# A change to a kernel

A Trainium2 kernel in Tile. Each change is traced through the code before it is run; then its result is given, and at the end why.

## The inputs

From the reference program:

~~~python
D_MODEL = 1024
BATCH = 1
SEQ = 256
DEPTH = 1
CHUNK = 64
N_PREV_CHUNKS = 8
HEAD_DIM = 64
N_HEADS_A = 8
REL_CLIP = 128
N_HEADS_B = 8
N_KV_B = 2
N_IDX_HEADS = 8
IDX_DIM = 64
TOPK_MAX = 256
Q_BLOCK = 128
ROPE_THETA = 500000.0
ROT_DIM = HEAD_DIM // 4
D_FF = 2816
EPS = 1e-6
WIDTH_A = N_HEADS_A * HEAD_DIM
WIDTH_B = N_HEADS_B * HEAD_DIM
WIDTH_KV_B = N_KV_B * HEAD_DIM
SPLIT_SIZES = (WIDTH_A, WIDTH_A, WIDTH_A,
               WIDTH_B, WIDTH_KV_B, WIDTH_KV_B,
               N_IDX_HEADS * IDX_DIM, IDX_DIM,
               N_IDX_HEADS,
               D_MODEL, D_MODEL)
D_IN = sum(SPLIT_SIZES)
DEPTH_2 = 4
N_MIXERS = 3
SB_HEADS = 16
SB_HEAD_DIM = D_MODEL // SB_HEADS
SB_Q_BLOCK = 128
CONV_WIDTH = 3
GLA_HEADS = 4
GLA_DK = D_MODEL // 2
GLA_DV = D_MODEL
GLA_DK_HEAD = GLA_DK // GLA_HEADS
GLA_DV_HEAD = GLA_DV // GLA_HEADS
GLA_GATE_RANK = 16
GLA_GATE_NORMALIZER = 16.0
GLA_CHUNK = 64
D_FF_2 = 4 * D_MODEL
RMS_EPS = 1e-6
_drawn_inputs = setup_inputs
def setup_inputs(seed=0):
    out = dict(first_inputs(seed))
    for name, value in second_inputs(seed + 1).items():
        if name != "x":
            out[name + "_2"] = value
    return out
def setup_inputs(seed=0):
    import zlib
    import numpy as np
    out = dict(_drawn_inputs(seed))
    spreads = {}
    factors = {'n3_g': 3.928, 'gla_b_gate_2': 3.127, 'gla_head_norm_2': 6.81}
    for name, (base, spread) in spreads.items():
        noise = np.random.default_rng([zlib.crc32(name.encode()), seed]).standard_normal(out[name].shape)
        drawn = base * np.exp(spread * noise) if base else spread * noise
        out[name] = __import__('jax').numpy.asarray(drawn.astype(out[name].dtype))
    for name, factor in factors.items():
        out[name] = (out[name] * factor).astype(out[name].dtype)
    return out
~~~

## The kernel

This version passes the check below. Parts that the changes do not touch are left out, as marked.

~~~python
import math
from contextlib import ExitStack
import numpy as np
import concourse.bass as bass
import concourse.tile as tile
from concourse import mybir
from concourse._compat import with_exitstack
F32 = mybir.dt.float32
F32R = mybir.dt.float32r
I32 = mybir.dt.int32
AF = mybir.ActivationFunctionType
OP = mybir.AluOpType
PSUM = bass.MemoryType.PSUM
P = 128
T = 256
KB = 8
D = 1024
FF1 = 2816
EPS = 1e-6
BIG = 1e30
LAT = 0.0
NO_KEY, TAKEN = -3e38, -3.4e38
GLA_SCALE = 128 ** -0.5
V_N1, V_N2, V_N3, V_NF, V_NG, V_CW, V_HN, V_BG = 0, 8, 16, 24, 32, 160, 184, 192
class Stream:
    RAW = 4
    HL = 5
    AHEAD = 3
    def __init__(self, nc, raw, hl, pieces):
        self.nc, self.rawp, self.hlp = nc, raw, hl
        self.pieces = pieces
        self.raw, self.hi, self.lo = {}, {}, {}
        self.loaded = 0
        self.clk, self.ready = 0.0, 0.0
        self.at = {}
        self.mark = 1 << 30
        self.todo = []
        self.half = 0
        self.cur = -1
    def load(self):
        i, h = divmod(self.loaded, 2)
        if i >= len(self.pieces):
            return
        src, (a, b) = self.pieces[i]
        t = self.rawp.tile([P, 1024], F32, name=f"raw{i}_{h}", tag="raw", bufs=self.RAW)
        self.nc.sync.dma_start(t[:, :a // 2 * b].rearrange("p (a b) -> p a b", a=a // 2),
                               src[:, h * a // 2:(h + 1) * a // 2, :])
        self.raw[self.loaded] = t
        self.ready = self.at[self.loaded] = max(self.ready, self.clk + LAT) + 1.5
        self.loaded += 1
    def step(self, eng=None):
        i, h = divmod(self.half, 2)
        if i >= len(self.pieces):
            return
        while self.loaded <= self.half:
            self.load()
        a, b = self.pieces[i][1]
        n = a * b // 2
        if h == 0:
            self.hi[i] = self.hlp.tile([P, 2048], F32R, name=f"hi{i}", tag="hi", bufs=self.HL)
            self.lo[i] = self.hlp.tile([P, 2048], F32R, name=f"lo{i}", tag="lo", bufs=self.HL)
        s = slice(h * n, (h + 1) * n)
        hi, lo, raw = self.hi[i][:, s], self.lo[i][:, s], self.raw.pop(self.half)[:, :n]
        self.nc.scalar.copy(hi, raw)
        self.half += 1
        self.todo.append((lo, raw, hi, eng or self.nc.vector))
    def flush(self):
        for lo, raw, hi, eng in self.todo:
            eng.tensor_sub(lo, raw, hi.bitcast(F32))
            self.load()
        self.todo = []
    def first(self, src, x, done):
        nc = self.nc
        raw = {}
        for q in range(4):
            nc.sync.dma_start(x[:, 2 * q:2 * q + 2, :], src[:, 2 * q:2 * q + 2, :])
            for i in range(2):
                w, (a, b) = self.pieces[i]
                if q % 2 == 0:
                    raw[i, q // 2] = self.rawp.tile([P, 1024], F32, name=f"raw{i}_{q // 2}", tag="raw", bufs=self.RAW)
                t = raw[i, q // 2].rearrange("p (a b) -> p a b", b=256)
                nc.sync.dma_start(t[:, 2 * (q % 2):2 * (q % 2) + 2, :b], w[:, 2 * q:2 * q + 2, :])
        self.hi = {i: self.hlp.tile([P, 2048], F32R, name=f"hi{i}", tag="hi", bufs=self.HL) for i in range(2)}
        self.lo = {i: self.hlp.tile([P, 2048], F32R, name=f"lo{i}", tag="lo", bufs=self.HL) for i in range(2)}
        self.loaded = self.half = 4
        self.clk += 7
        for q in range(4):
            for k in (2 * q, 2 * q + 1):
                done(k)
            for i in range(2):
                w, (a, b) = self.pieces[i]
                step = 1 if q == 0 and i == 0 else 2
                ops = []
                for k in range(2 * q, 2 * q + 2, step):
                    r = raw[i, q // 2].rearrange("p (a b) -> p a b", b=256)[:, k % 4:k % 4 + step, :b]
                    hi, lo = (t[i][:, k * b:(k + step) * b].rearrange("p (a b) -> p a b", b=b)
                              for t in (self.hi, self.lo))
                    nc.scalar.copy(hi, r)
                    ops.append((lo, r, hi))
# ... lines 100 to 103 left out
    def tick(self, eng=None, n=2):
        self.flush()
        full = 2 * (self.cur + 1 + self.AHEAD)
        for _ in range(n if self.half < full - 2 else 1):
            if self.half < min(full, self.mark) and self.at.get(self.half, 1e9) <= self.clk:
                self.step(eng)
    def use(self):
        self.flush()
        self.cur += 1
        i = self.cur
        while self.half < 2 * (i + 1):
            self.step()
            self.flush()
        a, b = self.pieces[i][1]
        hi = self.hi[i][:, :a * b].rearrange("p (a b) -> p a b", a=a)
        lo = self.lo[i][:, :a * b].rearrange("p (a b) -> p a b", a=a)
        return hi, lo
def up_piece(w, c0, n=256):
    return (w[:, c0:c0 + n].rearrange("(k p) c -> p k c", p=P), (KB, n))
def down_piece(w, r0, n=256):
    return (w[r0:r0 + n, :].rearrange("(k p) c -> p k c", p=P), (n // P, D))
class Net:
    def __init__(self, ctx, tc, aps):
        self.tc, self.nc, self.aps = tc, tc.nc, aps
        ep = ctx.enter_context
        self.cp = ep(tc.tile_pool(name="cp", bufs=1))
        self.rawp = ep(tc.tile_pool(name="rawp", bufs=1))
        self.hlp = ep(tc.tile_pool(name="hlp", bufs=1))
        self.xp = ep(tc.tile_pool(name="xp", bufs=1))
        self.tp = ep(tc.tile_pool(name="tp", bufs=1))
        self.ps = ep(tc.tile_pool(name="ps", bufs=1, space=PSUM))
# ... lines 135 to 139 left out
    def nm(self, s):
        self.uid += 1
        return f"{s}_{self.uid}"
    def tmp(self, tag, n=T, dt=F32, bufs=2):
        return self.tp.tile([P, n], dt, name=self.nm(tag), tag=tag, bufs=bufs)
    def stmp(self, tag, n=T, dt=F32, bufs=2):
        return self.sp.tile([P, n], dt, name=self.nm(tag), tag=tag, bufs=bufs)
    def bank(self, other=False):
        tag = "AB"[self.side ^ other]
        return self.ps.tile([P, 512], F32, name=self.nm("bank"), tag=tag, bufs=4)
    def acc_banks(self, other=True):
        return [self.bank(other).rearrange("p (m t) -> p m t", t=T) for _ in range(4)]
    def v2(self, t):
        return t.rearrange("p (m t) -> p m t", t=T)
    def bc(self, s, n=2):
        return s[:, None, :T].to_broadcast([P, n, T])
    def xpair(self, dt=F32R):
        return [self.xp.tile([P, KB, T], dt, name=self.nm(n), tag=n, bufs=2) for n in ("xhi", "xlo")]
    def mm3(self, out, w, wk, x, xk, first, last, skip=False):
        mm = self.nc.tensor.matmul
        mm(out, w[0][wk], x[0][xk], start=first, stop=False, skip_group_check=skip)
        mm(out, w[0][wk], x[1][xk], start=False, stop=False, skip_group_check=skip)
        mm(out, w[1][wk], x[0][xk], start=False, stop=last, skip_group_check=skip)
    def split(self, src, hi, lo, g=None):
        nc = self.nc
        if g is None:
            nc.scalar.copy(hi, src)
            nc.vector.tensor_sub(lo, src, hi.bitcast(F32))
        else:
            nc.scalar.activation(hi, src, AF.Copy, scale=g)
            nc.vector.scalar_tensor_tensor(lo, src, g, hi.bitcast(F32), op0=OP.mult, op1=OP.subtract)
    def up(self, x, evac=None, nblk=2, mid=None):
        w = self.st.use()
        b = self.bank().rearrange("p (m t) -> p m t", t=T)
        for m in range(nblk):
            self.st.tick(n=1 if self.bg else 2)
# ... lines 176 to 187 left out
        return b
    def up_kouter(self, x, n=2, blks=(2, 2), hold=False):
        ws = [self.st.use() for _ in range(n)]
        if hold:
            self.st.mark = self.st.loaded
        bs = [self.bank().rearrange("p (m t) -> p m t", t=T) for _ in range(n)]
        mm = self.nc.tensor.matmul
        for k in range(KB):
            for xi, wis in ((0, (0, 1)), (1, (0,))):
# ... lines 197 to 207 left out
    def step(self, i):
        if self.bg is not None:
            for _ in range(self.bgn[i]):
                next(self.bg, None)
    def up_tok(self, x, n=T, mid=None):
        w = self.st.use()
        b = self.bank().rearrange("p (j c) -> p j c", j=2)
        for j in range(2):
            js = slice(j * P, j * P + P)
            self.st.tick(n=1 if self.bg else 2)
            for k in range(KB):
                for i, (xi, wi) in enumerate(((0, 0), (0, 1), (1, 0))):
                    self.nc.tensor.matmul(b[:, j, :n], x[xi][:, k, js], w[wi][:, k, :n],
                                          start=k == 0 and i == 0, stop=k == KB - 1 and i == 2)
            self.st.clk += 2.6
# ... lines 223 to 227 left out
    def down(self, w, x, acc, first):
        for k in range(2):
            self.st.tick()
            for m in range(KB):
                self.mm3(acc[m // 2][:, m % 2, :], w, (slice(None), k, slice(m * P, m * P + P)), x,
                         (slice(None), k), first and k == 0 and m % 2 == 0, False, skip=True)
            self.st.clk += 2.6
            self.st.flush()
    def down_last(self, wxs, acc, done, first=False, lead=2, mid=None):
        n = len(wxs)
        def part(j, m):
            w, x = wxs[j]
            for k in range(2):
                self.mm3(acc[m // 2][:, m % 2, :], w, (slice(None), k, slice(m * P, m * P + P)), x,
                         (slice(None), k), first and j == 0 and k == 0 and m % 2 == 0,
                         j == n - 1 and k == 1, skip=True)
# ... lines 244 to 247 left out
            for m in (2 * b, 2 * b + 1):
                while ahead < min(KB, m + lead):
                    if mid and ahead == mid[0]:
                        mid[1]()
                    for j in range(n - 1):
                        part(j, ahead)
                    ahead += 1
                part(n - 1, m)
            self.st.clk += 1.3 * n
            done(b, acc[b])
            if b < 2:
                self.st.tick(pool, 1)
            else:
                self.st.flush()
    def sumsq(self, m):
        nc = self.nc
        src = self.h[:, m, :]
        if m == 0:
            self.ss = self.tmp("ss", bufs=1)
        sq = self.tmp("sq", bufs=3) if m else self.ss
        if self.early:
            nc.scalar.activation(sq, src, AF.Square)
        else:
            nc.gpsimd.tensor_mul(sq, src, src)
        if m:
            nc.gpsimd.tensor_add(self.ss, self.ss, sq)
    def rstd(self, cols=False):
        nc = self.nc
        self.st.mark = 1 << 30
        b = self.bank(True)
        nc.tensor.matmul(b[:, :T], self.ones, self.ss, start=True, stop=True)
        n = T
        if cols:
            for j in range(2):
                nc.tensor.matmul(b[:, T + j:T + j + 1], self.ss[:, j * P:j * P + P],
                                 self.ones[:, :1], start=True, stop=True)
            n = T + 2
        l = self.tmp("ln", n=T + 2, bufs=1)
        nc.scalar.activation(l[:, :n], b[:, :n], AF.Ln, scale=1.0 / D, bias=self.eps)
        s = self.tmp("rstd", n=T + 2, bufs=1)
        nc.scalar.activation(s[:, :n], l[:, :n], AF.Exp, scale=-0.5)
        return s
    def tables(self, name):
        if self.table != name:
            self.table = name
            self.nc.scalar.preload_act_table_set(name)
    def end_plain(self, wxs, acc, gnext, update, lead=2):
        xn = self.xpair()
        def done(b, ps):
            ms = (2 * b, 2 * b + 1)
            update(self.h[:, 2 * b:2 * b + 2, :], ps)
            for m in ms:
                self.split(self.h[:, m, :], xn[0][:, m, :], xn[1][:, m, :], gnext(m))
            for m in ms:
                self.sumsq(m)
        self.down_last(wxs, acc, done, lead=lead)
        return xn
    def squares(self, sq, b, src, extra=None, first=None):
        nc = self.nc
        if b >= 2:
            s = sq.pop()
            nc.vector.tensor_add(s, s, sq[0])
            sq[0] = s
        if b == 3:
            nc.vector.tensor_add(s[:, :T], s[:, :T], s[:, T:])
            if extra is not None:
                nc.vector.tensor_add(s[:, :T], s[:, :T], extra)
            sq[0] = s[:, :T]
        if first is not None:
            first()
        if b < 3:
            sq.append(self.tmp("sqw", 2 * T))
            nc.scalar.activation(self.v2(sq[-1]), src, AF.Square)
        else:
            for j in range(2):
                sq.append(self.tmp("sq", bufs=3))
                nc.scalar.activation(sq[-1], src[:, j, :], AF.Square)
    def rms_of(self, sq, eps):
        nc = self.nc
        b = self.bank()
        for i, t in enumerate(sq):
            nc.tensor.matmul(b[:, :T], self.ones, t, start=i == 0, stop=i == 2)
        self.st.clk += 4
        r = self.tmp("rpost", bufs=1)
        nc.scalar.activation(r, b[:, :T], AF.Ln, scale=1.0 / D, bias=eps)
        nc.scalar.activation(r, r, AF.Exp, scale=-0.5)
        return r
    def renew(self, xn, gnext, f, out=None):
        nc = self.nc
        def lo(m):
            nc.vector.scalar_tensor_tensor(xn[1][:, m, :], self.h[:, m, :], gnext(m), xn[0][:, m, :].bitcast(F32),
                                           op0=OP.mult, op1=OP.subtract)
            self.sumsq(m)
        for m in range(KB):
            h = self.h[:, m, :]
            f(m)
            if gnext and m < 1:
                nc.vector.tensor_scalar(xn[0][:, m, :], h, gnext(m), None, op0=OP.mult)
            elif gnext:
                nc.scalar.activation(xn[0][:, m, :], h, AF.Copy, scale=gnext(m))
            if out is not None:
                nc.sync.dma_start(out[:, m, :], h)
            if gnext and m >= 1:
                lo(m - 1)
        if gnext:
            lo(KB - 1)
    def end_norm(self, wxs, acc, gpost, gnext, extra=None, lead=2, out=None, mid=None):
        nc = self.nc
        xn = self.xpair() if gnext else None
        sq = []
        self.tables("natural_log_exp_and_others")
        self.down_last(wxs, acc, lambda b, ps: self.squares(sq, b, ps, extra), lead=lead, mid=mid)
        r = self.rms_of(sq, self.eps if extra is None else 0.0)
        def f(m):
            t = self.tmp("t")
            h = self.h[:, m, :]
            nc.vector.scalar_tensor_tensor(t, acc[m // 2][:, m % 2, :], gpost(m), r, op0=OP.mult, op1=OP.mult)
            nc.vector.tensor_add(h, h, t)
        self.renew(xn, gnext, f, out)
        return xn
    def end_final(self, wxs, acc, update, gnorm, gnext):
        nc = self.nc
        xn = self.xpair() if gnext else None
        sq = []
        self.tables("natural_log_exp_and_others")
        def done(b, ps):
            h = self.h[:, 2 * b:2 * b + 2, :]
            self.squares(sq, b, h, first=lambda: update(h, ps))
        self.down_last(wxs, acc, done)
        r = self.rms_of(sq, self.eps)
        def f(m):
            h = self.h[:, m, :]
            nc.vector.scalar_tensor_tensor(h, h, gnorm(m), r, op0=OP.mult, op1=OP.mult)
        self.renew(xn, gnext, f)
        return xn
    def swiglu(self, x, gnext, gnorm=None):
        nc, st = self.nc, self.st
        NCH = FF1 // T
        sg, p = {}, {}
        def gate(ps):
            g = self.stmp("wide", 2 * T, bufs=3)
            nc.vector.tensor_mul(self.v2(g), ps, self.bc(self.s))
            sg[0] = self.stmp("sg", 2 * T)
            nc.scalar.activation(sg[0], g, AF.Silu)
            nc.gpsimd.tensor_mul(self.v2(sg[0]), self.v2(sg[0]), self.bc(self.s))
        def upp(c):
            p[c] = self.hidden()
            def f(ps):
                u = self.stmp("wide", 2 * T, bufs=3)
                nc.vector.tensor_mul(self.v2(u), ps, self.v2(sg[0]))
                self.split(self.v2(u), *p[c])
            return f
        bs = self.up_kouter(x)
        bs.append(self.up(x))
        self.tables("natural_log_exp_and_others")
        self.s = self.rstd()
        self.tables("silu_and_others")
        gate(bs[0])
        upp(0)(bs[1])
        gate(bs[2])
        acc = self.acc_banks()
# ... lines 409 to 414 left out
        def update(h, ps):
            nc.vector.scalar_tensor_tensor(h, ps, 0.5, h, op0=OP.mult, op1=OP.add)
# ... lines 417 to 420 left out
    def hidden(self):
        return [self.sp.tile([P, 2, T], F32R, name=self.nm("p"), tag="p" + s, bufs=4) for s in ("hi", "lo")]
    def relu2(self, x, gpost, gnext, out=None):
        nc, st = self.nc, self.st
        NCH = 16
        p = {}
        def evac(c):
            p[c] = self.hidden()
            def f(ps):
                r = self.stmp("wide", 2 * T, bufs=3)
                nc.scalar.activation(self.v2(r), ps, AF.Relu)
                q = self.stmp("sg", 2 * T)
                nc.vector.tensor_mul(q, r, r)
                self.split(self.v2(q), *p[c])
            return f
# ... lines 436 to 439 left out
        for c in range(2, NCH):
            self.up(x, evac(c))
            self.down(st.use(), p[c - 2], acc, c == 2)
            if c == 3:
                b = self.bank()
                nc.tensor.matmul(b[:, :T], self.ones, self.ss, start=True, stop=True)
                v = self.stmp("v2")
                nc.vector.tensor_scalar(v, b[:, :T], 1.0 / D, EPS, op0=OP.mult, op1=OP.add)
# ... lines 448 to 451 left out
    def conv(self, x, gpost, gnext):
# ... lines 453 to 455 left out
        def c_ev(j, ps):
            cu[j] = self.stmp("wide", 2 * T, bufs=3)
            nc.vector.tensor_mul(self.v2(cu[j]), ps, self.bc(self.s2))
        def u_ev(j, ps):
            hp[j] = self.sp.tile([P, 2, T + 2], F32, name=self.nm("hp"), tag="hp", bufs=2)
# ... lines 461 to 471 left out
        def b_ev(j, ps):
            t = self.stmp("wide", 2 * T, bufs=3)
            nc.vector.tensor_mul(self.v2(t), ps, self.v2(hp[j]))
            js = slice(2 * j, 2 * j + 2)
            self.split(self.v2(t), y[0][:, js, :], y[1][:, js, :])
        bs = self.up_kouter(x, hold=True)
        self.tables("natural_log_exp_and_others")
        def mid():
            self.s = self.rstd()
            self.s2 = self.stmp("s2")
            nc.vector.tensor_mul(self.s2, self.s[:, :T], self.s[:, :T])
            c_ev(0, bs[0])
            u_ev(0, bs[1])
# ... lines 485 to 496 left out
    def vec(self, base):
        return lambda m: self.vecs[:, base + m:base + m + 1]
    def stick(self, x, gpost, gnext):
        nc, st = self.nc, self.st
        mm = nc.tensor.matmul
        G = 3 * 2 * T
        tri = self.sp.tile([P, P], F32, name=self.nm("tri"), tag="tri")
        ntri = self.sp.tile([P, P], F32R, name=self.nm("ntri"), tag="ntri")
        none = self.sp.tile([P, P], F32R, name=self.nm("none"), tag="none")
        cap = self.sp.tile([P, T], F32, name=self.nm("cap"), tag="cap")
# ... lines 507 to 509 left out
        nc.vector.tensor_copy(ntri, tri)
        nc.vector.tensor_scalar(none, self.ones, -1.0, None, op0=OP.mult)
        nc.gpsimd.memset(cap, BIG)
        nc.gpsimd.affine_select(cap, cap, pattern=[[1, T]], base=0, channel_multiplier=-1,
# ... lines 514 to 518 left out
        def qk(j, b, d, c):
            d[j] = self.sp.tile([P, 2, T], F32, name=self.nm("qk"), tag="q" if d is q else "k", bufs=2)
            nc.vector.scalar_tensor_tensor(d[j], b, c, self.bc(self.s), op0=OP.mult, op1=OP.mult)
        def val(j, b):
            v[j] = self.sp.tile([P, 2, T], F32, name=self.nm("v"), tag="v", bufs=2)
            for i in range(2):
                nc.scalar.activation(v[j][:, i, :], b[:, i, :], AF.Copy, scale=self.s[:, T + i:T + i + 1])
        def scores(j, bank):
            z[j] = zs = [bank() for _ in range(4)]
            for i in range(2):
                for e in range(2):
# ... lines 530 to 537 left out
            hi = self.sp.tile([P, G], F32R, name=self.nm("sphi"), tag="sphi")
            lo = self.sp.tile([P, G], F32R, name=self.nm("splo"), tag="splo")
            zm = self.sp.tile([P, G], F32, name=self.nm("zm"), tag="zm")
            a = self.sp.tile([P, G], F32, name=self.nm("za"), tag="za")
            sp[j] = hi, lo
            for i in range(4):
# ... lines 544 to 552 left out
                nc.scalar.activation(a[:, c], a[:, c], AF.Exp, scale=-1.0)
                nc.scalar.activation(a[:, c], a[:, c], AF.Ln, bias=self.ones[:, :1])
            for i in range(3):
                c = slice(i * 2 * T, (i + 1) * 2 * T)
                nc.vector.scalar_tensor_tensor(a[:, c], zm[:, c], 0.0, a[:, c], op0=OP.max, op1=OP.add)
                self.split(a[:, c], hi[:, c], lo[:, c])
        def suffix(j):
            zs, G2 = z[j], 2 * T
            for i in (2, 3, 0, 1):
                for n, t in enumerate(sp[j]):
                    mm(zs[i][:, :G2 if i < 2 else T], ntri, t[:, part[i]], start=False, stop=n == 1,
                       skip_group_check=True)
            for i in range(2):
                for n, t in enumerate(sp[j]):
                    mm(zs[i].rearrange("p (h q) -> p h q", h=2)[:, :, P:], none,
                       t[:, part[2 + i]].rearrange("p (h q) -> p h q", h=2),
                       start=False, stop=n == 1, skip_group_check=True)
            w[j] = self.sp.tile([P, G], F32, name=self.nm("w"), tag="za")
            for i in (2, 3, 0, 1):
# ... lines 572 to 576 left out
        def weigh(j):
            b = self.bank().rearrange("p (i t) -> p i t", i=2)
            for i in range(2):
                for e in range(2):
                    r = slice(64 * e, 64 * e + 64)
                    c = slice(64 * (2 * i + e), 64 * (2 * i + e) + 64)
                    h = 2 * e + i
                    mm(b[r, i, :], v[j][:, 0, c], w[j][:, h * T:h * T + T], start=True, stop=False)
                    mm(b[r, i, P:], v[j][:, 1, c], w[j][:, 4 * T + h * P:4 * T + h * P + P], start=False, stop=True)
            js = slice(2 * j, 2 * j + 2)
            self.split(b, o[0][:, js, :], o[1][:, js, :])
        bs = self.up_kouter(x, hold=True)
        self.tables("natural_log_exp_and_others")
        def mid():
            self.s = self.rstd(cols=True)
            qk(0, bs[0], q, 0.125)
            qk(0, bs[1], k, 1.0)
        bs.append(self.up_tok(x, mid=mid))
        val(0, bs[2])
        att = lambda: self.bank(True)
        scores(0, att)
        for j in range(1, 4):
# ... lines 599 to 603 left out
            scores(j, att)
        acc = self.acc_banks(False)
        self.side ^= 1
        oj = lambda j: [t[:, 2 * j:2 * j + 2, :] for t in o]
        self.down(st.use(), oj(0), acc, True)
        self.down(st.use(), oj(1), acc, False)
        suffix(3)
        wx = [(st.use(), oj(2)), (st.use(), oj(3))]
        xn = self.end_norm(wx, acc, gpost, gnext, lead=8, mid=(6, lambda: weigh(3)))
        return xn
    def gla(self, x, gpost, gnext):
        nc, st, sp = self.nc, self.st, self.sp
        mm = nc.tensor.matmul
        t4 = lambda n, dt=F32: sp.tile([P, 4, T], dt, name=self.nm(n), tag=n)
        gup = sp.tile([16, 4, P], F32, name=self.nm("gup"), tag="gup")
        nc.gpsimd.dma_start(gup, self.aps["gla_w_gate_up_2"])
        mask = sp.tile([P, 8, P], mybir.dt.uint8, name=self.nm("mask"), tag="mask")
        one = sp.tile([P, T], F32, name=self.nm("one"), tag="one")
        nc.gpsimd.memset(one, 1.0)
        qk, cum, v = sp.tile([P, 4, 2, T], F32, name=self.nm("qk"), tag="qk"), t4("cum"), {}
        k, q = qk[:, :, 0, :], qk[:, :, 1, :]
        o, g = [t.rearrange("p (h d) t -> p h d t", d=2) for t in self.xpair(F32)]
        rr = sp.tile([P, 4, T], F32, name=self.nm("rr"), tag="rr")
        S = {}
        stage = o.rearrange("p h d t -> p (h d t)")[:, :8 * P].rearrange("p (n t) -> p n t", t=P)
        nc.gpsimd.dma_start(stage, self.aps["gla_mask"])
        def qk_ev(t, j, b, c):
            nc.vector.scalar_tensor_tensor(t[:, 2 * j:2 * j + 2, :], b, c, self.bc(self.s), op0=OP.mult, op1=OP.mult)
        def gates(b):
            al = sp.tile([16, T], F32, name=self.nm("al"), tag="al")
            nc.vector.tensor_mul(al, b[:16, :T], self.s[:16, :T])
            yield
            for i in range(2):
                c = self.bank(True)
                d = self.v2(c)
                for e in range(2):
# ... lines 640 to 647 left out
                nc.scalar.activation(a, a, AF.Exp, scale=-1.0)
                nc.scalar.activation(a, a, AF.Ln, bias=self.ones[:, :1])
                nc.vector.scalar_tensor_tensor(a, n, 0.0, a, op0=OP.max, op1=OP.add)
                for e in range(2):
                    h = 2 * i + e
                    nc.vector.tensor_tensor_scan(cum[:, h, :], one, a[:, e * T:e * T + T], 0.0, op0=OP.mult, op1=OP.add)
        def level(h, B):
# ... lines 655 to 663 left out
            a = qk[:, h, 0, :]
            kq_in = bass.AP(tensor=a.tensor, offset=a.offset, ap=[list(a.ap[0]), [2 * B, n], [T + B, 2], [1, B]])
            nc.vector.tensor_mul(K, E, kq_in)
            return kq
        LV = (64, 32, 16, 8, 4, 2, 1)
        def scores(h, i, ops, bank):
            b = bank[i % 2].rearrange("p (n t) -> p n t", t=P)
            for n in range(2):
                for t in range(2):
# ... lines 673 to 678 left out
            if i == 0:
                S[h] = sp.tile([P, 3, P], F32, name=self.nm("S"), tag="S", bufs=2)
# ... lines 681 to 684 left out
        def heads(banks):
            todo = [(h, i) for h in range(4) for i in range(5)]
            ops = {}
            def prep(n):
                if n < len(todo):
                    h, i = todo[n]
                    if i < 4:
                        ops[h, i] = [level(h, B) for B in LV[2 * i:2 * i + 2]]
                    else:
                        ops[h, i] = level(h, P)
            def finish(h):
                mm(banks[3][:, :T], self.ones, sq[h][:, :T], start=True, stop=True)
                r = rr[:, h, :]
                nc.scalar.activation(r, banks[3][:, :T], AF.Ln, scale=1.0 / T, bias=self.eps)
                nc.scalar.activation(r, r, AF.Exp, scale=-0.5)
# ... lines 700 to 704 left out
            for n, (h, i) in enumerate(todo):
# ... lines 706 to 710 left out
                if i == 4:
# ... lines 712 to 716 left out
                    for d in range(2):
                        c = slice(d * P, d * P + P)
                        mm(b[:, d, :], v[h][:, 0, c], S[h][:, :2, :], start=True, stop=False)
                        mm(b[:, d, P:], v[h][:, 1, c], S[h][:, 2, :], start=False, stop=True)
                    nc.scalar.copy(o[:, h, :, :], b)
                    sq[h] = self.tmp("sqw", 2 * T)
# ... lines 723 to 728 left out
        def val(j):
            b = self.up_tok(x)
            v[j] = sp.tile([P, 2, T], F32, name=self.nm("v"), tag="v", bufs=4)
            for i in range(2):
                nc.scalar.activation(v[j][:, i, :], b[:, i, :], AF.Copy, scale=self.s[:, T + i:T + i + 1])
        def gate(j):
            b = self.up(x)
            nc.vector.tensor_mul(g[:, j, :, :], b, self.bc(self.s))
# ... lines 737 to 744 left out
        b = self.up(x)
        banks = [self.bank(True) for _ in range(4)]
        bg = heads(banks)
        next(bg)
# ... lines 749 to 752 left out
        steps = ((0, 0), (1, 2), (2, 2), (2, 2), (2, 2), (2, 2), (2, 2))
        for j in range(4):
            self.bgn = steps[j]
            val(j)
        for j in range(3):
            self.bgn = steps[4 + j]
            gate(j)
        for _ in bg:
            pass
        self.bg = None
        def out(j, yj):
            for d in range(2):
                t = o[:, j, d, :]
                hn = self.vecs[:, V_HN + 2 * j + d:V_HN + 2 * j + d + 1]
                nc.vector.scalar_tensor_tensor(t, t, hn, rr[:, j, :], op0=OP.mult, op1=OP.mult)
                nc.vector.tensor_mul(t, t, g[:, j, d, :])
            self.split(o[:, j, :, :], *yj)
        self.tables("silu_and_others")
        for j in range(3):
            nc.scalar.activation(g[:, j, :, :], g[:, j, :, :], AF.Silu)
        y0 = [sp.tile([P, 2, T], F32R, name=self.nm("y0"), tag="v", bufs=4) for _ in range(2)]
        out(0, y0)
        gate(3)
        nc.scalar.activation(g[:, 3, :, :], g[:, 3, :, :], AF.Silu)
        acc = self.acc_banks(False)
        self.side ^= 1
        y = self.xpair()
        yj = lambda j: [t[:, 2 * j:2 * j + 2, :] for t in y] if j else y0
        for j in range(1, 4):
            out(j, yj(j))
        for j in range(2):
            self.down(st.use(), yj(j), acc, j == 0)
        wx = [(st.use(), yj(2)), (st.use(), yj(3))]
        xn = self.end_norm(wx, acc, gpost, gnext, lead=4)
        return xn
    def mixer1(self, x, gnext):
        nc, st, sp, aps = self.nc, self.st, self.sp, self.aps
        mm, dv = nc.tensor.matmul, nc.vector
        cst = sp.tile([P, 2 * P + 2 * T], F32, name=self.nm("cst"), tag="cst")
        nc.gpsimd.dma_start(cst, aps["rope"])
        ident, rot = cst[:, :P], cst[:, P:2 * P]
        cs, sn = cst[:, 2 * P:2 * P + T], cst[:, 2 * P + T:]
        big = lambda dt=F32: sp.tile([P, 4, T], dt, name=self.nm("big"), tag="big", bufs=7)
        qi, kikb, raw = big(), sp.tile([P, 2, T], F32, name=self.nm("kikb"), tag="kikb"), {}
        vw = sp.tile([P, 2, 136], F32, name=self.nm("vw"), tag="vw")
        ga = gb = None
        def rope_in(key, b):
            raw[key] = b, self.stmp("raw", 2 * T, bufs=3)
            nc.scalar.copy(self.v2(raw[key][1]), b)
        def rope_out(key, out, c):
            r = raw.pop(key)[1]
            b = self.bank()
            mm(b, rot, r, start=True, stop=True)
            dv.scalar_tensor_tensor(out, self.v2(r), c, self.bc(cs), op0=OP.mult, op1=OP.mult)
            dv.scalar_tensor_tensor(self.v2(r), self.v2(b), c, self.bc(sn), op0=OP.mult, op1=OP.mult)
            dv.tensor_add(out, out, self.v2(r))
        wk = [sp.tile([P, n], F32, name=self.nm("wk"), tag=f"wk{i}") for i, n in enumerate((P, T))]
        m8 = sp.tile([P, 2, 8], F32, name=self.nm("m8"), tag="m8")
        def index(j, banks):
            b0, b1 = banks[0], banks[1]
            for e in range(2):
                r = slice(64 * e, 64 * e + 64)
                mm(banks[2 * e][:, :T], qi[r, j, P:], kikb[r, 0, :], start=True, stop=True, skip_group_check=True)
                mm(banks[2 * e + 1][:, :P], qi[r, j, :P], kikb[r, 0, :P], start=True, stop=True)
            for e in range(2):
                h = 2 * j + e
                for i, n in ((1, T), (0, P)):
                    t = self.stmp("pt", P + T, bufs=3)[:, :n]
                    nc.scalar.activation(t, banks[2 * e + 1 - i][:, :n], AF.Relu, scale=0.125)
                    w = vw[:, i, P + h:P + h + 1]
                    if h == 0:
                        dv.tensor_scalar(wk[i], t, w, None, op0=OP.mult)
                    else:
                        dv.scalar_tensor_tensor(wk[i], t, w, wk[i], op0=OP.mult, op1=OP.add)
        def choose():
            dv.memset(wk[0][:64, 64:], NO_KEY)
            dv.memset(wk[1][:64, 192:], NO_KEY)
            for _ in range(8):
                for i in range(2):
                    dv.max(m8[:, i, :], wk[i])
                    dv.match_replace(out=wk[i], in_to_replace=m8[:, i, :], in_values=wk[i], imm_value=TAKEN)
                yield
            for i in range(2):
                dv.tensor_scalar(wk[i], wk[i], NO_KEY * 1.1, -BIG, op0=OP.is_gt, op1=OP.mult)
        def attend(banks, oa, ob, kq, bias, vals):
            n = 16
            p, pt, sums = {}, {}, {}
            for i in range(n + 3):
                next(ch, None)
                if i < n:
                    q, k = kq(i)
                    b = banks[i % 2]
                    mm(b[:, :P], q[:, :P], k[:, :P], start=True, stop=True, skip_group_check=True)
                    mm(b[:, P:P + T], q[:, P:], k, start=False, stop=True, skip_group_check=True)
                if 0 <= i - 2 < n:
                    t = banks[2]
                    a = p.pop(i - 2)
                    for c in range(3):
                        nc.tensor.transpose(t[:, c * P:c * P + P], a[:, c * P:c * P + P], ident)
                    pt[i - 2] = self.stmp("pt", P + T, bufs=3)
                    nc.scalar.copy(pt[i - 2], t[:, :P + T])
                if 0 <= i - 3:
                    h = i - 3
                    v0, v1 = vals(h)
                    a = pt.pop(h)
                    b = self.v2(banks[3])[half(h % 2), h // 2 % 2, :]
                    mm(b, v0, a[:, :T], start=True, stop=False, skip_group_check=True)
                    mm(b[:, P:], v1, a[:, T:], start=False, stop=True, skip_group_check=True)
                    if h % 4 == 3:
                        hs = slice(h % 8 // 2 - 1, h % 8 // 2 + 1)
                        o = oa if h < 8 else ob
                        self.split(self.v2(banks[3]), o[0][:, hs, :], o[1][:, hs, :])
                if i < n:
                    b = banks[i % 2]
                    p[i] = self.stmp("pr", P + T, bufs=3)
                    sums[i] = sm = self.stmp("sm", 6, bufs=4)
                    bs = bias(i)
                    for c, (a, z) in enumerate(((0, P), (P, P + T))):
                        dv.tensor_tensor_reduce(p[i][:, a:z], b[:, a:z], bs[c], scale=1.0, scalar=-3.0e38, op0=OP.add,
                                                op1=OP.max, accum_out=sm[:, c:c + 1])
                    dv.tensor_scalar(sm[:, 2:4], sm[:, :2], -1.0, None, op0=OP.mult)
                    for c, (a, z) in enumerate(((0, P), (P, P + T))):
                        nc.scalar.activation(p[i][:, a:z], p[i][:, a:z], AF.Exp, bias=sm[:, 2 + c:3 + c],
                                             accum_out=sm[:, 4 + c:5 + c])
                if 0 <= i - 1 < n:
                    sm = sums.pop(i - 1)
                    dv.reciprocal(sm[:, 4:6], sm[:, 4:6])
                    for c, (a, z) in enumerate(((0, P), (P, P + T))):
                        dv.tensor_scalar(p[i - 1][:, a:z], p[i - 1][:, a:z], sm[:, 4 + c:5 + c], None, op0=OP.mult)
                yield
        bt = {}
        def load_bias(h):
            if h < 8:
                bt[h] = sp.tile([P, P + T], F32, name=self.nm("bias"), tag="bias", bufs=3)
                nc.gpsimd.dma_start(bt[h], aps["rel_bias"][h])
        def bias_a(h):
            load_bias(h + 2)
            b = bt.pop(h)
            nc.gpsimd.memset(b[:64, 64:P], -BIG)
            nc.gpsimd.memset(b[:64, P + 192:], -BIG)
            return b[:, :P], b[:, P:]
        bs = self.up_kouter(x)
        for i in range(2):
            rope_in(i, bs[i])
        b = self.up(x)
        rope_in(2, b)
        self.tables("natural_log_exp_and_others")
        self.s = self.rstd(cols=True)
        self.tables("exp_and_others")
        for t in (cs, sn):
            dv.tensor_mul(t, t, self.s[:, :T])
        b = self.up_tok(x, 200)
        for i in range(2):
            nc.scalar.activation(vw[:, i, :P], b[:, i, :P], AF.Copy, scale=self.s[:, T + i:T + i + 1])
            dv.tensor_scalar(vw[:, i, P:], b[:, i, 192:200], self.s[:, T + i:T + i + 1], 8 ** -0.5,
# ... lines 908 to 910 left out
        va = sp.tile([P, 2, 512], F32, name=self.nm("va"), tag="big", bufs=7)
# ... lines 912 to 915 left out
        def q_ev(t, j, b, c):
            dv.scalar_tensor_tensor(t[:, 2 * j:2 * j + 2, :], b, c, self.bc(self.s), op0=OP.mult, op1=OP.mult)
# ... lines 918 to 920 left out
        q_ev(qa, 0, b, 0.125)
        banks = [self.bank(True) for _ in range(4)]
        def idx():
            for j in range(4):
                index(j, banks)
                yield
# ... lines 927 to 946 left out
        def tanh():
            if late:
                nc.scalar.activation(late[0], late[0], AF.Tanh, scale=0.5)
                late.pop()
# ... lines 951 to 958 left out
        for _ in self.bg:
# ... lines 960 to 965 left out
        self.down_last([(st.use(), two(oa, 0)), (st.use(), two(oa, 1))], pa, lambda b, ps: None, first=True, lead=8)
        pb = self.acc_banks(False)
        def merge(b, ps):
            bs = slice(2 * b, 2 * b + 2)
            for g, q in ((ga, pa[b]), (gb, ps)):
                dv.scalar_tensor_tensor(g[:, bs, :], g[:, bs, :], 1.0, q, op0=OP.add, op1=OP.mult)
            dv.tensor_add(ga[:, bs, :], ga[:, bs, :], gb[:, bs, :])
            self.split(ga[:, bs, :], mg[0][:, bs, :], mg[1][:, bs, :])
# ... lines 974 to 977 left out
        def update(h, ps):
            dv.scalar_tensor_tensor(h, ps, 0.5, h, op0=OP.mult, op1=OP.add)
        return self.end_plain([(st.use(), two(mg, j)) for j in (2, 3)], acc, gnext, update, lead=4)
    def pieces(self, plan):
        a = self.aps
        L = []
        def swi(wi, wo):
            n = FF1 // T
            for c in range(n):
                L.append(up_piece(wi, c * T))
                L.append(up_piece(wi, FF1 + c * T))
                if c >= 2:
                    L.append(down_piece(wo, (c - 2) * T))
            for c in (n - 2, n - 1):
                L.append(down_piece(wo, c * T))
        def rel(wu, wd):
            for c in range(16):
                L.append(up_piece(wu, c * T))
                if c >= 2:
                    L.append(down_piece(wd, (c - 2) * T))
            for c in (14, 15):
                L.append(down_piece(wd, c * T))
        def cnv(wi, wo):
            for j in range(4):
                for o in (D, 2 * D, 0):
                    L.append(up_piece(wi, o + j * T))
                if 1 <= j < 3:
                    L.append(down_piece(wo, (j - 1) * T))
            for j in (2, 3):
                L.append(down_piece(wo, j * T))
        def stick(wi, wo):
            for j in range(4):
                for o in (0, D, 2 * D):
                    L.append(up_piece(wi, o + j * T))
            for j in range(4):
                L.append(down_piece(wo, j * T))
        def gla(wi, wl, wo):
            L.append(up_piece(wl, 0, 32))
            L.append(up_piece(wi, 0))
            L.append(up_piece(wi, 512))
            for c in (256, 768):
                L.append(up_piece(wi, c))
            for j in range(8):
                L.append(up_piece(wi, 1024 + j * T))
            for j in range(4):
                L.append(down_piece(wo, j * T))
        def mix(wi, wa, wb, wo):
            for c in range(2):
                L.append(up_piece(wi, c * T))
            L.append(up_piece(wi, 512))
            L.append(up_piece(wi, 768, 200))
            for c in range(16):
                L.append(up_piece(wi, 968 + c * T))
            for w in (wa, wb, wo):
                for j in range(w.shape[0] // T):
                    L.append(down_piece(w, j * T))
        for s in plan:
            if s == "m1":
                mix(a["w_in"], a["w_branch_a"], a["w_branch_b"], a["w_out"])
            elif s == "f1":
                swi(a["ffn1_w_in"], a["ffn1_w_out"])
            elif s == "f2":
                swi(a["ffn2_w_in"], a["ffn2_w_out"])
            elif s[:2] == "ff":
                rel(a["ffn_w_up_2"][int(s[2])], a["ffn_w_down_2"][int(s[2])])
            elif s == "cv":
                cnv(a["conv_w_in_2"], a["conv_w_out_2"])
            elif s == "gl":
                gla(a["gla_w_in_2"], a["gla_w_low"], a["gla_w_o_2"])
            elif s[:2] == "sb":
                stick(a["sb_w_qkv_2"][int(s[2])], a["sb_w_o_2"][int(s[2])])
        return L
    def run(self, plan):
        nc, a = self.nc, self.aps
        self.ones = self.cp.tile([P, P], F32, name="ones")
        nc.vector.memset(self.ones, 1.0)
        self.eps = self.cp.tile([P, 1], F32, name="eps")
        nc.vector.memset(self.eps, EPS)
        self.tables("natural_log_exp_and_others")
        self.vecs = self.cp.tile([P, a["vecs"].shape[1]], F32, name="vecs")
        nc.sync.dma_start(self.vecs, a["vecs"])
        self.h = self.cp.tile([P, KB, T], F32, name="h")
        self.st = Stream(nc, self.rawp, self.hlp, self.pieces(plan))
        out = a["out"].rearrange("(k p) t -> p k t", p=P)
        ng = lambda i, j: self.vec(V_NG + 8 * (4 * i + j))
        pre = {"f1": self.vec(V_N1), "m1": self.vec(V_N2), "f2": self.vec(V_N3), "sb0": ng(0, 0), "ff0": ng(0, 2),
               "cv": ng(1, 0), "ff1": ng(1, 2), "gl": ng(2, 0), "ff2": ng(2, 2), "sb1": ng(3, 0), "ff3": ng(3, 2)}
        post = {"sb0": ng(0, 1), "ff0": ng(0, 3), "cv": ng(1, 1), "ff1": ng(1, 3), "gl": ng(2, 1), "ff2": ng(2, 3),
                "sb1": ng(3, 1), "ff3": ng(3, 3)}
        x = self.xpair()
        warm = self.bank(False)
        for _ in range(8):
            nc.tensor.matmul(warm[:, :P], self.ones, self.ones, start=True, stop=True)
        self.early = False
        def split(m):
            self.sumsq(m)
            src, g = self.h[:, m, :], pre[plan[0]](m)
            if m > 0:
                return self.split(src, x[0][:, m, :], x[1][:, m, :], g)
            nc.vector.tensor_scalar(x[0][:, m, :], src, g, None, op0=OP.mult)
            nc.vector.scalar_tensor_tensor(x[1][:, m, :], src, g, x[0][:, m, :].bitcast(F32),
                                           op0=OP.mult, op1=OP.subtract)
        self.st.first(a["xT"].rearrange("(k p) t -> p k t", p=P), self.h, split)
        for i, s in enumerate(plan):
            nxt = pre[plan[i + 1]] if i + 1 < len(plan) else None
            self.early = nxt is not None and plan[i + 1][:2] != "ff"
            last = {"out": out} if nxt is None else {}
            with self.tc.tile_pool(name=self.nm("sp"), bufs=1) as self.sp:
                if s in ("f1", "f2"):
                    x = self.swiglu(x, nxt, self.vec(V_NF) if s == "f2" else None)
                elif s == "m1":
                    x = self.mixer1(x, nxt)
                elif s[:2] == "ff":
                    x = self.relu2(x, post[s], nxt, **last)
                elif s == "cv":
                    x = self.conv(x, post[s], nxt)
                elif s[:2] == "sb":
                    x = self.stick(x, post[s], nxt)
                elif s == "gl":
                    x = self.gla(x, post[s], nxt)
        if s[:2] != "ff":
            nc.sync.dma_start(out, self.h)
PLAN = ("f1", "m1", "f2", "sb0", "ff0", "cv", "ff1", "gl", "ff2", "sb1", "ff3")
@with_exitstack
def tile_kernel(ctx: ExitStack, tc: tile.TileContext, plan=PLAN, **aps):
    Net(ctx, tc, aps).run(plan)
def rope_constants():
    f = np.float32
    d = np.arange(P) % 64
    freq = np.power(f(500000.0), -np.arange(0, 16, 2, dtype=f) / f(16)).astype(f)
    ang = np.arange(T, dtype=f)[None, :] * freq[:, None]
    on = (d < 16)[:, None]
    cos = np.where(on, np.cos(ang)[d % 8], f(1))
    sin = np.where(on, np.sin(ang)[d % 8], f(0))
    rot = np.zeros((P, P), f)
    for p in range(P):
        if d[p] < 8:
            rot[p + 8, p] = -1
        elif d[p] < 16:
            rot[p - 8, p] = 1
    return np.concatenate([np.eye(P, dtype=f), rot, cos, sin], axis=1).astype(f)
def host_inputs(inputs):
    f = lambda n: np.asarray(inputs[n])
    c = np.ascontiguousarray
    arrays = {}
    arrays["xT"] = c(f("x")[0].T)
    vs = [f("n1_g")[0], f("n2_g")[0], f("n3_g")[0], f("nf_g")]
    vs += list(f("norm_gains_2").reshape(16, D)) + list(f("conv_w_2")[0])
    vs += [f("gla_head_norm_2")[0].reshape(D), f("gla_b_gate_2")[0]]
    arrays["vecs"] = c(np.concatenate([v.reshape(-1, P).T for v in vs], axis=1))
    for n in ("ffn1_w_in", "ffn1_w_out", "ffn2_w_in", "ffn2_w_out"):
        arrays[n] = c(f(n)[0])
    wi = f("w_in")[0]
    qa, ka, va, qb, kb, vb, qi, ki, wx, ga, gb = np.split(
        wi, np.cumsum([512, 512, 512, 512, 128, 128, 512, 64, 8, 1024]).tolist(), axis=1)
    qb = qb.reshape(D, 2, 4, 64).transpose(0, 2, 1, 3).reshape(D, 512)
    arrays["w_in"] = c(np.concatenate([qi, ki, ki, kb, vb, ki, wx, qa, ka, va, qb, ga, gb], axis=1))
    for n in ("w_branch_a", "w_branch_b", "w_out"):
        arrays[n] = c(f(n)[0])
    t = np.arange(T)
    d = np.clip(t[:, None] - t[None, :], -128, 128) + 128
    d = np.concatenate([d[:P, :P], d[P:]], axis=1)
    arrays["rel_bias"] = c(f("rel_bias")[0][:, d])
    arrays["rope"] = rope_constants()
    wi = f("gla_w_in_2")[0]
    arrays["gla_w_low"] = c(np.pad(wi[:, 3072:], ((0, 0), (0, 16))))
    arrays["gla_w_in_2"] = c(wi[:, :3072])
    arrays["gla_w_gate_up_2"] = c(f("gla_w_gate_up_2")[0].reshape(16, 4, P))
    t = np.arange(P)
    ms = [(t[:, None] // (2 * b) == t[None, :] // (2 * b)) & (t[:, None] // b % 2 == 0) & (t[None, :] // b % 2 == 1)
# ... lines 1148 to 1154 left out
def kernel(**inputs):
    import concourse.bacc as bacc
    from concourse.bass_utils import run_bass_kernel_spmd
    nc = bacc.Bacc("TRN2", target_bir_lowering=False, num_devices=1)
    arrays, aps = {}, {}
    for name, a in host_inputs(inputs).items():
        arrays["in_" + name] = a
        aps[name] = nc.dram_tensor("in_" + name, a.shape, mybir.dt.from_np(a.dtype), kind="ExternalInput").ap()
    aps["out"] = nc.dram_tensor("out_0_dram", (D, T), F32, kind="ExternalOutput").ap()
# ... lines 1164 to 1168 left out
~~~

## The check

Each version is built for the chip and then run in the instruction-level simulator with its race detector on. The run must end, and the outputs must be finite and agree with the reference within bounds. A version can fail by a data race, a semaphore race, a deadlock, NaN or inf, wrong values, a read of memory that it has not written, or a refusal by the build. The simulator fills memory that was never written with NaN and refuses most reads of bytes that still belong to an earlier tile. Tile gives a tile its slot at its first write; tiles of one tag take their slots in the order in which the code first writes them, while other ready work may be reordered; a deadlock over slots is found when the kernel is built.

## Change 1, to the kernel above

~~~diff
--- before.py
+++ after.py
@@ -827,7 +827,7 @@
         def choose():
             dv.memset(wk[0][:64, 64:], NO_KEY)
             dv.memset(wk[1][:64, 192:], NO_KEY)
-            for _ in range(8):
+            for _ in range(20):
                 for i in range(2):
                     dv.max(m8[:, i, :], wk[i])
                     dv.match_replace(out=wk[i], in_to_replace=m8[:, i, :], in_values=wk[i], imm_value=TAKEN)
@@ -1065,8 +1065,8 @@
         post = {"sb0": ng(0, 1), "ff0": ng(0, 3), "cv": ng(1, 1), "ff1": ng(1, 3), "gl": ng(2, 1), "ff2": ng(2, 3),
                 "sb1": ng(3, 1), "ff3": ng(3, 3)}
         x = self.xpair()
-        warm = self.bank(False)
-        for _ in range(8):
+        warm = self.bank(True)
+        for _ in range(20):
             nc.tensor.matmul(warm[:, :P], self.ones, self.ones, start=True, stop=True)
         self.early = False
         def split(m):
~~~

### Trace

1. The diff, hunk by hunk.
 - `choose()`: the round count goes from 8 to 20. It touches `wk[0]` [128,128], `wk[1]` [128,256] and `m8`, all on the Vector engine.
 - `run`: `warm` moves from `bank(False)` to `bank(True)`, and its matmuls go from 8 to 20. It touches the PSUM tags "A" and "B", one 2 KiB bank of [P,512] each.

2. What does one round do? `dv.max(m8[:, i, :], wk[i])` takes eight values, and `match_replace(... imm_value=TAKEN)` overwrites them with -3.4e38. Eight rounds take 64 keys per row. The closing `tensor_scalar(wk[i], wk[i], NO_KEY * 1.1, -BIG, op0=OP.is_gt, op1=OP.mult)` tests against -3.3e38, so taken keys get bias 0 and the others get -1e30. In rows 0..63 of `wk[0]`, 64 columns are visible and 64 hold NO_KEY = -3e38, so 8 rounds take exactly the visible ones. Round 9 already takes eight keys that belong to the hidden half. The selected set is therefore different whatever the timing.

3. When do the rounds run? `choose()` is a generator that yields after each round. The visible driver is `next(ch, None)` at the top of `attend`, whose loop has n + 3 = 19 trips. The creation of `ch` and the `kq`/`bias` for heads 8..15 fall in left-out lines 927 to 946. The printed counts fit a start at trip 0: before the change, trips 0..7 run rounds 1..8 and trip 8 runs the final `tensor_scalar`, just before `bias(8)`, the first head beyond `if h < 8`.

4. After the change on that schedule, trip 0 runs round 1, trip 8 runs round 9 and trip 15 runs round 16. Trip 18 runs round 19. The final `tensor_scalar` would need call 21, and `attend` makes only 19. Heads 8..15 thus read `wk` in its raw state, with index scores, NO_KEY and TAKEN mixed.

5. Is raw `wk` still finite at trip 8? For rows 0..63 of `wk[0]`, 72 entries are TAKEN and 56 hold -3e38. The reduce is `scalar=-3.0e38, op0=OP.add, op1=OP.max`, so the maximum is about -3e38. The NO_KEY entries give exp(0) = 1 and the sum is near 56. Rows 64..127 keep 56 ordinary scores. The result is finite, though it attends to the wrong keys. A middle trip, 12, has run 13 rounds: 104 taken, 24 left, still a positive sum.

6. Trip 15, the last head: 16 rounds times 8 is 128, the whole width of `wk[0]`. Rows 64..127 have no hidden keys, so in them every ordinary score is gone and all 128 entries equal -3.4e38. Adding a small attention score leaves -3.4e38. Taking `scalar=-3.0e38` as the start value of the max, `sm[:, 0]` is -3e38, negated to 3e38. The Exp argument is -3.4e38 + 3e38 = -4e37, so each of the 128 results is 0 and `accum_out` is 0.

7. What meets that zero? On trip 16, `dv.reciprocal(sm[:, 4:6], sm[:, 4:6])` turns it into inf. Then `dv.tensor_scalar(p[i - 1][:, a:z], ..., sm[:, 4 + c:5 + c], None, op0=OP.mult)` forms 0 * inf = NaN. The transpose, the value matmul and `self.split(self.v2(banks[3]), ...)` carry it into `ob`, `merge` and `h`. The column block for `wk[1]` has 256 entries with 128 taken, so it stays finite, but that does not help the first block.

8. Could the added rounds race with the bias reads? Rounds and reduces share the tiles `wk[i]` in program order, and Tile tracks the read-then-write pairs on them, so each later round waits where needed. The extra writes are ordered. `wk[0]` and `wk[1]` keep their shapes and tags, so no space changes.

9. The warm-up: `bank(True)` picks the other tag, four buffers each. All 20 matmuls write `warm[:, :P]` with `start=True`, and the Trainium skill's PSUM page states that `first_mm` clears bits and overwrites. Nobody reads `warm`, all writers are TensorE, and `self.ones` was memset before. The slot is freed after the last one, so a later `rstd` or `acc_banks` request for that tag can be met. `self.side`'s initial value is left out, but either tag has four slots. Nothing fails here.

10. Weighing: on the schedule of step 3, the changed selection gives wrong finite numbers in heads 8..14, and head 15 reaches an all-TAKEN row, a zero sum and NaN. A non-finite output outranks the mismatch. The remaining doubt is whether left-out lines drain `ch` before head 8, or whether `scalar` is no floor for the max; either would leave finite wrong values. The forecast is failure by NaN.

Verdict before the run: it produces NaN or inf (chance of passing: 2 in 100).

### Result

The version produced NaN or inf.

~~~text
NonfiniteError: sm_208_3614 has 128 nonfinite elements, 100%
~~~

## Why change 1 failed

Another version passed the same check. Against the failing version:

~~~diff
--- before.py
+++ after.py
@@ -19,6 +19,7 @@
 EPS = 1e-6
 BIG = 1e30
 LAT = 0.0
+WARM = 0
 NO_KEY, TAKEN = -3e38, -3.4e38
 GLA_SCALE = 128 ** -0.5
 V_N1, V_N2, V_N3, V_NF, V_NG, V_CW, V_HN, V_BG = 0, 8, 16, 24, 32, 160, 184, 192
@@ -322,12 +323,17 @@
             for j in range(2):
                 sq.append(self.tmp("sq", bufs=3))
                 nc.scalar.activation(sq[-1], src[:, j, :], AF.Square)
+    def warm(self, n):
+        b = self.bank()
+        for _ in range(n):
+            self.nc.tensor.matmul(b[:, :P], self.ones, self.ones, start=True, stop=True)
     def rms_of(self, sq, eps):
         nc = self.nc
         b = self.bank()
         for i, t in enumerate(sq):
             nc.tensor.matmul(b[:, :T], self.ones, t, start=i == 0, stop=i == 2)
         self.st.clk += 4
+        self.warm(WARM)
         r = self.tmp("rpost", bufs=1)
         nc.scalar.activation(r, b[:, :T], AF.Ln, scale=1.0 / D, bias=eps)
         nc.scalar.activation(r, r, AF.Exp, scale=-0.5)
@@ -827,7 +833,7 @@
         def choose():
             dv.memset(wk[0][:64, 64:], NO_KEY)
             dv.memset(wk[1][:64, 192:], NO_KEY)
-            for _ in range(20):
+            for _ in range(8):
                 for i in range(2):
                     dv.max(m8[:, i, :], wk[i])
                     dv.match_replace(out=wk[i], in_to_replace=m8[:, i, :], in_values=wk[i], imm_value=TAKEN)
@@ -1065,9 +1071,7 @@
         post = {"sb0": ng(0, 1), "ff0": ng(0, 3), "cv": ng(1, 1), "ff1": ng(1, 3), "gl": ng(2, 1), "ff2": ng(2, 3),
                 "sb1": ng(3, 1), "ff3": ng(3, 3)}
         x = self.xpair()
-        warm = self.bank(True)
-        for _ in range(20):
-            nc.tensor.matmul(warm[:, :P], self.ones, self.ones, start=True, stop=True)
+        self.warm(10)
         self.early = False
         def split(m):
             self.sumsq(m)
~~~

The fault is `for _ in range(20):` in `choose()`. Each round takes eight keys of `wk[0]`, which is 128 wide, so 16 rounds turn every entry of all 128 rows into `TAKEN`, hidden keys included. `attend` calls `next(ch, None)` once per trip. If `ch` starts at trip 0 (its creation is in left-out lines), round 16 falls on trip 15, the last head, and the closing `tensor_scalar`, the 21st call, never comes in 19 trips.

The masked maximum is then the floor -3e38. Exp sees -3.4e38 + 3e38 = -4e37 and gives 0, the accumulated sum is 0, and `dv.reciprocal(sm[:, 4:6], ...)` makes inf. The message's 128 elements at 100% fit one [128,1] column of `sm`. Likely it is column 4, met as the scalar of the next `tensor_scalar`, since the reciprocal itself covers 256 elements. The message does not name the instruction.

The return to `range(8)` cures this: 64 keys are taken and, on that schedule, the bias is converted at trip 8, before its first user. The deciding rule is the code's arithmetic. A chip would be harmed too: the code selects the wrong keys and divides by a zero sum whatever the checker does (not run on a chip).

The trace in hindsight. Step 6 decided it: 16 × 8 = 128 empties `wk[0]`, and step 7 follows the zero sum into the reciprocal. The message names `sm`, so the first nonfinite value is the inf of step 7, ahead of the NaN that step 10 forecasts. Recounted: 72 taken and 56 left after 9 rounds, 104 and 24 after 13, and the closing `tensor_scalar` after 20 rounds needs call 21. Steps 3 and 4 rested on left-out lines for where `ch` starts and who reads `wk`. The result supports zero sums and settles step 10's doubt against a merely finite mismatch; it does not show the exact head.

To carry over. When the round count of a generator stepped by another loop changes, count its calls against that loop's trips and its first reader. Also multiply rounds by keys taken per round and compare with the row width, since an emptied row, read before the closing `tensor_scalar` and with the floor `scalar=-3.0e38` of the max above `TAKEN`, gives a zero softmax sum.
